# A change to a kernel

A Trainium2 kernel in raw Bass. Each change is traced through the code before it is run; then its result is given, and at the end why.

## The inputs

From the reference program:

~~~python
D_MODEL = 1024
BATCH = 1
SEQ = 256
DEPTH = 2
D_MIX = D_MODEL
RET_HEADS = 4
RET_HEAD_DIM = 128
RET_WIDTH = RET_HEADS * RET_HEAD_DIM
RET_CHUNK = 128
GDN_HEADS = 4
GDN_HEAD_DIM = 128
GDN_WIDTH = GDN_HEADS * GDN_HEAD_DIM
GDN_CHUNK = 64
CONV_K = 5
D_FF = 2816
MEM_LEN = 256
XATTN_HEADS = 4
XATTN_HEAD_DIM = D_MODEL // XATTN_HEADS
ROPE_BASE = 10000.0
NORM_EPS = 1e-6
N_SUBLAYERS = 4
IN_COLS = 4 * RET_WIDTH + 4 * GDN_WIDTH + 4 * GDN_HEADS
IN_SPLITS = (RET_WIDTH, 2 * RET_WIDTH, 3 * RET_WIDTH, 4 * RET_WIDTH,
             4 * RET_WIDTH + 3 * GDN_WIDTH, 4 * RET_WIDTH + 4 * GDN_WIDTH,
             4 * RET_WIDTH + 4 * GDN_WIDTH + 2 * GDN_HEADS)
DEPTH_2 = 1
SSM_EXPAND = 2
SSM_D_INNER = SSM_EXPAND * D_MODEL
SSM_HEAD_DIM = 64
SSM_N_HEADS = SSM_D_INNER // SSM_HEAD_DIM
SSM_N_GROUPS = 4
SSM_D_STATE = 128
SSM_CONV = 4
SSM_CHUNK = 128
SSM_CONV_DIM = SSM_D_INNER + 2 * SSM_N_GROUPS * SSM_D_STATE
ATT_HEAD_DIM = 128
ATT_HEADS_PER_GROUP = 4
def setup_inputs(seed=0):
    out = dict(first_inputs(seed))
    for name, value in second_inputs(seed + 1).items():
        if name != "x":
            out[name + "_2"] = value
    return out
def setup_inputs(seed=0):
    import zlib
    import numpy as np
    out = dict(_drawn_inputs(seed))
    spreads = {}
    factors = {'gdn_norm': 3.676,
     'norm_mix_2': 3.123,
     'b_gate_2': 22.393,
     'conv_b_2': 8.0,
     'd_skip_2': 30.528,
     'ssm_norm_2': 5.119,
     'norm_ffn_2': 3.335}
    for name, (base, spread) in spreads.items():
        noise = np.random.default_rng([zlib.crc32(name.encode()), seed]).standard_normal(out[name].shape)
        drawn = base * np.exp(spread * noise) if base else spread * noise
        out[name] = __import__('jax').numpy.asarray(drawn.astype(out[name].dtype))
    for name, factor in factors.items():
        out[name] = (out[name] * factor).astype(out[name].dtype)
    return out
~~~

## The kernel

This version passes the check below. Parts that the changes do not touch are left out, as marked.

~~~python
from contextlib import ExitStack
import numpy as np
import concourse.bass as bass
from concourse import mybir
F32 = mybir.dt.float32
F32R = mybir.dt.float32r
I32 = mybir.dt.int32
AF = mybir.ActivationFunctionType
ALU = mybir.AluOpType
AX = mybir.AxisListType.X
P = 128
SEQ = 256
NT = SEQ // P
D = 1024
KT = D // P
# ... lines 16 to 19 left out
EPS = 1e-6
UNIT = 2048
RING = 3
LAYER_UNITS = 102
FFN_UNITS = 3 * CH
# ... lines 25 to 29 left out
TWO_PI = 2.0 * np.pi
C_IDENT, C_ONES, C_UI, C_LI = 0, 128, 256, 384
C_REL = 512
C_INV = 1024
C_LEN = 1032
# ... lines 35 to 65 left out
    half = np.arange(64, dtype=np.float32)
    inv = (np.float32(10000.0) ** (-half / np.float32(64))).astype(np.float32)
    ang = (np.arange(SEQ, dtype=np.float32)[None, :] * inv[:, None]).astype(np.float64)
# ... lines 69 to 74 left out
    def count(self, name, k=1):
        self.n[name] = self.n.get(name, 0) + k
        return self.value(name, self.n[name])
    def skip(self, name, k=1):
        self.n[name] = self.n.get(name, 0) + k
    def value(self, name, value):
        return value if self.i is None else self.i * self.per[name] + value
# ... lines 82 to 87 left out
        self.before = dict(self.p.n)
# ... lines 89 to 102 left out
def build(nc, a, out, stop=99, dump=None):
    ctx = ExitStack()
    with ctx:
        def sb(name, shape, dt=F32):
            return ctx.enter_context(nc.sbuf_tensor(name, shape, dt))
        sems = {}
# ... lines 109 to 112 left out
        sems = Sems()
        raw = [sb(f"raw{i}", [P, UNIT]) for i in range(RING)]
# ... lines 115 to 117 left out
        uT = [sb("uT_hi", [P, KT, SEQ], F32R), sb("uT_lo", [P, KT, SEQ], F32R)]
        mT = [sb("memT_hi", [P, KT, SEQ], F32R), sb("memT_lo", [P, KT, SEQ], F32R)]
        hT = [sb("hT_hi", [P, 4, SEQ], F32R), sb("hT_lo", [P, 4, SEQ], F32R)]
        rows = sb("rows", [P, 3, D])
        cst = sb("cst", [P, C_LEN])
        lvl = sb("lvl", [P, 7 * P], mybir.dt.bfloat16)
        msk4 = sb("msk4", [P, 4, P], mybir.dt.bfloat16)
        small = sb("small", [P, 488])
        st = sb("st", [P, 64])
        A = 15616
        arena = sb("arena", [P, A])
        bank = [ctx.enter_context(nc.psum_tensor(f"bank{i}", [P, 512], F32)) for i in range(8)]
        ident = cst[:, C_IDENT:C_IDENT + P]
        ones = cst[:, C_ONES:C_ONES + P]
        UI = cst[:, C_UI:C_UI + P]
        LI = cst[:, C_LI:C_LI + P]
        def view(off, *dims):
            n = int(np.prod(dims))
            v = arena[:, off:off + n]
            if len(dims) == 2:
                return v.rearrange("p (a b) -> p a b", a=dims[0])
            if len(dims) == 3:
                return v.rearrange("p (a b c) -> p a b c", a=dims[0], b=dims[1])
# ... lines 141 to 146 stand in the diff
        memx = view(11312, NT, D)
        cin = view(0, 12, 260)
        sq = view(0, 8, 256)
# ... lines 150 to 170 left out
        cosT = sb("cosT", [P, SEQ])
        sinT = sb("sinT", [P, SEQ])
# ... lines 173 to 187 left out
        ysb = view(13568, NT, D)
# ... lines 189 to 198 left out
        Z_DT, Z_AL, Z_DS, Z_CW, Z_CB, Z_BG, Z_WD = 0, 32, 64, 96, 192, 216, 232
# ... lines 200 to 205 left out
        @block.sync
# ... lines 207 to 217 stand in the diff
                    sp.dma_start(raw[s][:], a["w"][i * RING + (RING + s)]).then_inc(sems[f"raw_landed{s}"], 16)
            sp.wait_ge(sems["out_ready"], 1)
            sp.dma_start(out[0].rearrange("(t p) d -> p t d", p=P), x[:]).then_inc(sems["stored"], 16)
            sp.wait_ge(sems["stored"], 16)
        @block.gpsimd
        def _(pool):
# ... lines 224 to 230 left out
        def _(act):
            p = Prog(act)
            state = {"split": 0, "row": 0}
            def fn(o, i, f, **k):
                return act.activation(o, i, f, **k)
# ... lines 236 to 243 left out
                        act.wait_ge(sems["unit_done"], p.value("unit_done", n - RING + 1))
# ... lines 245 to 248 left out
            def row():
                r = state["row"]
                if r < N_ROWS:
# ... lines 252 to 270 stand in the diff
                for n, b in enumerate(banks):
# ... lines 272 to 286 stand in the diff
                    fn(sg[q], bank[4 + 2 * q][:, :], AF.Silu).then_inc(sems["silu_gate"], 1)
                    split()
                    act.wait_ge(sems["ff_product"], p.count("ff_product"))
                    fn(hT[0][:, 2 * q:2 * q + 2, :], hb[q].rearrange("p (a b) -> p a b", a=2), AF.Copy)\
# ... lines 291 to 303 stand in the diff
                       "ff_product": 2}
                s0 = state["split"]
                with p.loop((CH - 5) // 2, per):
                    chunk(3, u0 + 8)
                    chunk(4, u0 + 11)
                state["split"] = s0 + 6 * ((CH - 5) // 2)
# ... lines 310 to 348 stand in the diff
                m0 = base + FFN_UNITS
                split_to(m0)
                act.wait_ge(sems["conv_pad"], p.count("conv_pad"))
                for j in range(6):
                    act.wait_ge(sems["unit_done"], p.value("unit_done", m0 + j + 1))
                    fn(cin[:, 2 * j:2 * j + 2, 2:258], bank[j][:, :].rearrange("p (a b) -> p a b", a=2), AF.Copy)\
                        .then_inc(sems["conv_in"], 1)
# ... lines 356 to 359 left out
                    act.wait_ge(sems["unit_done"], p.value("unit_done", u + 1))
# ... lines 361 to 370 left out
                    act.wait_ge(sems["unit_done"], p.value("unit_done", u + 1))
# ... lines 372 to 387 left out
                for g in range(3):
# ... lines 389 to 391 left out
                    if g < 2:
                        fn(sq[:, 4 * g:4 * g + 4, :], cout[:, 4 * g:4 * g + 4, :], AF.Square).then_inc(sems["squares"], 1)
                    else:
                        fn(st[:, 50:51], cout[:, 8, 0:1], AF.Copy).then_inc(sems["v_ready"], 1)
# ... lines 396 to 409 stand in the diff
                for j in range(4):
                    u = m0 + 16 + j
                    split_to(u)
                    act.wait_ge(sems["unit_done"], p.value("unit_done", u + 1))
# ... lines 414 to 419 left out
                for pair in range(2):
# ... lines 421 to 427 left out
                    for l in range(1, 7):
                        for s in range(2):
                            act.wait_ge(sems[f"act_bank{4 * s}"], p.count(f"act_bank{4 * s}"))
                            fn(G[s][0], bank[4 * s][:, :].rearrange("p (a b) -> p a b", a=4), AF.Copy)\
                                .then_inc(sems[f"act_read{4 * s}"], 1)
                    for s in range(2):
                        act.wait_ge(sems[f"act_bank{4 * s + 1}"], p.count(f"act_bank{4 * s + 1}"))
# ... lines 435 to 441 stand in the diff
                    act.wait_ge(sems["unit_done"], p.value("unit_done", u + 1))
                    fn(vx[:, :, j * 256:(j + 1) * 256], bank[j][:, :].rearrange("p (a b) -> p a b", a=2), AF.Copy)\
                        .then_inc(sems[f"act_read{j}"], 1)
# ... lines 445 to 455 stand in the diff
                for j in range(4):
                    u = m0 + 28 + j
                    split_to(u)
                    act.wait_ge(sems["unit_done"], p.value("unit_done", u + 1))
# ... lines 460 to 462 left out
                for h in range(HEADS):
                    act.wait_ge(sems["xmax"], p.count("xmax"))
                    for t in range(NT):
                        r = fn(px[h % 2][:, t, :], bank[4 + h % 2][:, t * 256:(t + 1) * 256], AF.Exp, scale=1.0 / 16,
                               bias=st[:, 2 * h + t + 12:2 * h + t + 13], accum_out=st[:, 2 * h + t + 20:2 * h + t + 21])
                    r.then_inc(sems["xexp"], 1)
                    act.wait_ge(sems[f"act_bank{6 + h % 2}"], p.count(f"act_bank{6 + h % 2}"))
                    fn(pxT[h % 2], bank[6 + h % 2][:, :].rearrange("p (a b) -> p a b", a=2), AF.Copy)\
                        .then_inc(sems[f"act_read{6 + h % 2}"], 1)
                    act.wait_ge(sems[f"act_bank{h % 2}"], p.count(f"act_bank{h % 2}"))
                    fn(uT[0][:, 2 * h:2 * h + 2, :], bank[h % 2][:, :].rearrange("p (a b) -> p a b", a=2), AF.Copy)\
# ... lines 474 to 483 stand in the diff
                row()
                last = ffn(base + 69)
# ... lines 486 to 492 stand in the diff
                return bank[b][:, :].rearrange("p (a b) -> p a b", a=2)
# ... lines 494 to 500 stand in the diff
            row()
# ... lines 502 to 509 left out
            for g in range(SSM_GROUPS):
# ... lines 511 to 513 left out
                    act.wait_ge(sems["unit_done"], p.value("unit_done", u + j + 1))
                    fn(cin2[:, 2 * j:2 * j + 2, 3:259], half2(2 + j), AF.Copy).then_inc(sems["conv_in"], 1)
                for j in range(2):
                    split_to(u + 3 + j)
                    act.wait_ge(sems["unit_done"], p.value("unit_done", u + 4 + j))
# ... lines 519 to 534 left out
                for hp in range(4):
                    act.wait_ge(sems["ssm_arg"], p.count("ssm_arg"))
                    fn(Eb[hp % 2], Eb[hp % 2], AF.Exp).then_inc(sems["ssm_decay"], 1)
# ... lines 538 to 544 stand in the diff
                for j in range(9):
                    g, kind = j // 3, j % 3
                    split_to(u + j)
                    act.wait_ge(sems["unit_done"], p.value("unit_done", u + j + 1))
# ... lines 549 to 559 left out
                for hh in range(2):
                    o = 48 * hh
                    gf = gat[:, :, :].rearrange("p a b -> p (a b)")
                    for g in range(3):
                        act.wait_ge(sems["att_max"], p.count("att_max"))
                        for t in range(NT):
                            c = o + 2 * g + t
                            r = fn(Pb[hh][:, g, t, :], Pb[hh][:, g, t, :], AF.Exp, bias=gf[:, c:c + 1],
                                   accum_out=gf[:, c + 6:c + 7])
# ... lines 569 to 578 left out
            for j in range(8):
                u = b2 + 38 + j
                split_to(u)
                act.wait_ge(sems["unit_done"], p.value("unit_done", u + 1))
                for q in range(2):
                    i = 2 * j + q
                    r = fn(gates[:, i, :], bank[j][:, q * SEQ:(q + 1) * SEQ], AF.Sigmoid,
                           bias=small[:, Z_BG + i:Z_BG + i + 1])
# ... lines 587 to 591 left out
            act.wait_ge(sems["mixed"], p.count("mixed"))
# ... lines 593 to 599 stand in the diff
            last = ffn(b2 + 60)
# ... lines 601 to 607 stand in the diff
            state = {"row": 0}
            tt, ts, stt = dve.tensor_tensor, dve.tensor_scalar, dve.scalar_tensor_tensor
# ... lines 610 to 613 left out
                return rows[:, r % 3, :]
# ... lines 615 to 621 stand in the diff
                    dve.wait_ge(sems["hi_part"], p.count("hi_part"))
# ... lines 623 to 640 stand in the diff
                    dve.wait_ge(sems["unit_done"], p.value("unit_done", g + 2))
                    tt(hb[q], sg[q], bank[5 + 2 * q][:, :], ALU.mult).then_inc(sems["ff_product"], 1)
                    dve.drain()
                    dve.wait_ge(sems["h_hi"], p.count("h_hi"))
# ... lines 645 to 650 stand in the diff
                    chunk(3, u0 + 8)
# ... lines 652 to 692 stand in the diff
# ... lines 693 to 696 left out
                m0 = base + FFN_UNITS
# ... lines 698 to 712 left out
                        dve.wait_ge(sems["conv_in"], p.count("conv_in"))
# ... lines 714 to 728 left out
                dve.tensor_copy(gat[:, :, 16:24], ab[:, :, 8:16]).then_inc(sems["dve_read0"], 1)
# ... lines 730 to 755 left out
                for t in range(NT):
# ... lines 757 to 770 left out
                    dve.tensor_reduce(st[:, 12 + 4 * t:16 + 4 * t], sqt, AX, ALU.add).then_inc(sems["ret_sq"], 1)
                for t in range(NT):
# ... lines 773 to 779 stand in the diff
# ... lines 780 to 789 left out
                tt(gat[:, :, 40:48], bc[:, :, 8:16], gat[:, :, 24:32], ALU.subtract).then_inc(sems["dve_read0"], 1)
# ... lines 791 to 889 left out
# ... lines 890 to 903 stand in the diff
                prenorm(x)
                lo_parts(uT, (4, 5, 6, 7))
                for h in range(HEADS):
# ... lines 907 to 916 left out
                    for t in range(NT):
                        r = ts(px[h % 2][:, t, :], px[h % 2][:, t, :], den[:, t:t + 1], None, ALU.mult)
                    r.then_inc(sems["xprob"], 1)
# ... lines 920 to 932 stand in the diff
# ... lines 933 to 944 left out
                .then_inc(sems["dve_read0"], 1)
# ... lines 946 to 961 left out
            for g in range(SSM_GROUPS):
                dve.wait_ge(sems["conv_in"], p.count("conv_in", 3))
# ... lines 964 to 979 left out
                dve.tensor_copy(btok, bank[0][:, 256:384]).then_inc(sems["dve_read0"], 1)
# ... lines 981 to 1020 left out
                for c in range(2):
                    tt(ysb[:, c, yc], ytmp[:, c, :], zg[:, c, :], ALU.mult).then_inc(sems["y_raw"], 1)
# ... lines 1023 to 1029 stand in the diff
            gf = gat[:, :, :].rearrange("p a b -> p (a b)")
# ... lines 1031 to 1086 left out
                dve.wait_ge(sems["unit_done"], p.value("unit_done", b2 + 46 + 2 * c + 2))
# ... lines 1088 to 1092 left out
                dve.wait_ge(sems["unit_done"], p.value("unit_done", b2 + 54 + n // 2 + 1))
# ... lines 1094 to 1098 left out
            for n in range(4):
                dve.wait_ge(sems["hi_part"], p.count("hi_part"))
                if n == 0:
                    dve.drain()
# ... lines 1103 to 1110 stand in the diff
                        r.then_inc(sems[("bank_added", "x_ready")[h]], 1)
            add_banks(b2 + 59)
            prenorm(x)
            lo_parts(uT, (4, 5, 6, 7))
# ... lines 1115 to 1121 stand in the diff
        def _(pe):
            p = Prog(pe)
            state = {"unit": 0}
            last_reader = {}
            def acquire(b, reader):
                if reader is None:
                    return
                if b in last_reader:
                    pe.wait_ge(sems[last_reader[b]], p.count(last_reader[b]))
                last_reader[b] = f"{reader}_read{b}" if reader in ("act", "dve") else reader
# ... lines 1132 to 1135 left out
            def unit():
                s = state["unit"] % RING
# ... lines 1138 to 1148 stand in the diff
                r.then_inc(sems["unit_done"], 1)
            def proj_tok(b, reader, src):
# ... lines 1151 to 1158 left out
                r.then_inc(sems["unit_done"], 1)
            def proj_rows(src, k0, first, last):
                w = unit()
                for t in range(NT):
                    for h in range(2):
                        if first:
                            acquire(2 * t + h, "dve")
                        for k in range(2):
                            c = slice(k * D + h * 512, k * D + (h + 1) * 512)
# ... lines 1168 to 1196 stand in the diff
                gate_up(0)
                down(1)
                for b in range(4, 8):
                    del last_reader[b]
                with p.loop((CH - 3) // 2, {"w_lo": 6, "h_lo": 2}):
                    for q in range(2):
                        proj_T(6 - 2 * q, None, src)
                        proj_T(7 - 2 * q, None, src)
                        down(q)
                state["unit"] += 6 * ((CH - 3) // 2 - 1)
                down(0, last=True)
# ... lines 1208 to 1222 stand in the diff
                    proj_tok(b, "tok_out", uT)
# ... lines 1224 to 1390 left out
                        r.then_inc(sems[f"dve_bank{4 * s}"], 1)
# ... lines 1392 to 1406 stand in the diff
                def xscores(h):
# ... lines 1408 to 1438 left out
                for j in range(4):
                    proj_rows(uT, 2 * j, j == 0, j == 3)
# ... lines 1441 to 1447 stand in the diff
            transposes(ub, (4, 5, 6, 7), "u_ready")
# ... lines 1449 to 1458 left out
            for g in range(SSM_GROUPS):
# ... lines 1460 to 1470 left out
                pe.wait_ge(sems["conv_in"], p.count("conv_in", 3))
                pe.wait_ge(sems["tok_out"], p.count("tok_out", 2))
# ... lines 1473 to 1479 stand in the diff
                    ck = slice(c * P, (c + 1) * P)
# ... lines 1481 to 1520 left out
            for pr in range(2):
# ... lines 1522 to 1541 left out
                for hh in range(2):
# ... lines 1543 to 1559 left out
                    r.then_inc(sems[f"act_bank{3 * hh}"], 1)
            for j in range(8):
                proj_T(j, "gates_out", uT)
# ... lines 1563 to 1569 stand in the diff
                    w = unit()
                    for q in range(2):
# ... lines 1572 to 1574 left out
                        src = (mT, uT)[half]
# ... lines 1576 to 1579 left out
                    r.then_inc(sems["unit_done"], 1)
# ... lines 1581 to 1590 left out
                r.then_inc(sems["unit_done"], 1)
            pe.wait_ge(sems["mixed_lo"], p.count("mixed_lo", 4))
            for j in range(4):
                proj_rows(uT, 2 * j, j == 0, j == 3)
# ... lines 1595 to 1601 stand in the diff
    f = {k: np.asarray(t) for k, t in v.items()}
# ... lines 1603 to 1615 left out
    def ffn(g, u, d):
        cols(g[:, 0:256])
        cols(u[:, 0:256])
        for c in range(1, CH):
            cols(g[:, c * 256:(c + 1) * 256])
            cols(u[:, c * 256:(c + 1) * 256])
            rws(d[(c - 1) * 256:c * 256])
        rws(d[(CH - 1) * 256:])
# ... lines 1624 to 1700 left out
~~~

## The check

Each version is built for the chip and then run in the instruction-level simulator with its race detector on. The run must end, and the outputs must be finite and agree with the reference within bounds. A version can fail by a data race, a semaphore race, a deadlock, NaN or inf, wrong values, a read of memory that it has not written, or a refusal by the build. The simulator fills memory that was never written with NaN and refuses most reads of bytes that still belong to an earlier tile.

## Change 1, to the kernel above

~~~diff
--- before.py
+++ after.py
@@ -141,6 +141,9 @@
             return v
         sg = [view(0 + 512 * i, 512) for i in range(2)]
         hb = [view(1024 + 512 * i, 512) for i in range(2)]
+        posi = view(13360, 256).bitcast(I32)
+        turns, angle = view(13616, 256), view(13872, 256)
+        lvl_f32 = view(14128, 7 * P)
         ub = view(6192, NT, D)
         tmpn = view(8240, NT, D)
         junk = view(10288, D)
@@ -207,11 +210,12 @@
         def _(sp):
             p = Prog(sp)
             sp.dma_start(x[:], a["x"]).then_inc(sems["x_in"], 16)
+            sp.dma_start(raw[0][:], a["w"][0]).then_inc(sems["raw_landed0"], 16)
             sp.dma_start(cst[:], a["cst"]).then_inc(sems["cst_in"], 16)
-            sp.dma_start(view(0, 256).bitcast(I32), a["pos"].to_broadcast((P, SEQ))).then_inc(sems["pos_in"], 16)
-            sp.dma_start(view(2048, 7 * P), a["lvl"]).then_inc(sems["lvl_in"], 16)
-            for s in range(RING):
+            for s in range(1, RING):
                 sp.dma_start(raw[s][:], a["w"][s]).then_inc(sems[f"raw_landed{s}"], 16)
+            sp.dma_start(posi, a["pos"].to_broadcast((P, SEQ))).then_inc(sems["pos_in"], 16)
+            sp.dma_start(lvl_f32, a["lvl"]).then_inc(sems["lvl_in"], 16)
             with p.loop(n_units // RING - 1, {"w_lo": RING}) as i:
                 for s in range(RING):
                     sp.wait_ge(sems["w_lo"], p.count("w_lo"))
@@ -252,19 +256,15 @@
                     act.dma_start(rows[:, r % 3, :], a["rows"][r:r + 1, :].to_broadcast((P, D)))\
                         .then_inc(sems[f"row_landed{r % 3}"], 16)
                 state["row"] += 1
-            def rstd_cols(o, i, n):
+            def root(o, i, n, eps=None):
                 act.drain()
-                fn(o, i, AF.Ln, scale=1.0 / n, bias=EPS_AP(i))
-                act.drain()
-                return fn(o, o, AF.Exp, scale=-0.5)
-            def EPS_AP(i):
-                return st[:, 60:61]
-            def prenorm(src, ready, u_last):
+                return fn(o, i, AF.Sqrt, scale=1.0 / n, bias=st[:, 60:61] if eps is None else eps)
+            def prenorm(src, ready):
                 for t in range(NT):
                     if ready:
                         act.wait_ge(sems[ready], p.count(ready))
                     fn(junk[:, :], src[:, t, :], AF.Square, accum_out=st[:, t:t + 1])
-                    rstd_cols(st[:, t:t + 1], st[:, t:t + 1], D).then_inc(sems["rstd"], 1)
+                    root(st[:, t:t + 1], st[:, t:t + 1], D).then_inc(sems["rms"], 1)
             def hi_parts(dst, banks, u_last=None, k0=0):
                 if u_last is not None:
                     act.wait_ge(sems["unit_done"], p.value("unit_done", u_last + 1))
@@ -272,15 +272,21 @@
                     act.wait_ge(sems[f"act_bank{b}"], p.count(f"act_bank{b}"))
                     fn(dst[0][:, k0 + 2 * n:k0 + 2 * n + 2, :], bank[b][:, :].rearrange("p (a b) -> p a b", a=2), AF.Copy)\
                         .then_inc(sems["hi_part"], 1)
-            def postnorm(u_last):
-                act.wait_ge(sems["unit_done"], p.value("unit_done", u_last + 1))
+            def postnorm(u_last, half):
+                fn(st[:, 62:63], st[:, 60:61], AF.Sqrt)
                 for t in range(NT):
+                    if t == 0:
+                        act.wait_ge(sems["first_rows"], p.count("first_rows"))
+                    else:
+                        act.wait_ge(sems["unit_done"], p.value("unit_done", u_last + 1))
                     for h in range(2):
-                        fn(junk[:, h * 512:(h + 1) * 512], bank[2 * t + h][:, :], AF.Square, accum_out=st[:, 4 + h:5 + h])
+                        fn(junk[:, h * 512:(h + 1) * 512], bank[2 * t + h][:, :], AF.Square,
+                           accum_out=st[:, 4 + 2 * t + h:5 + 2 * t + h])
                     act.drain()
-                    fn(st[:, 2 + t:3 + t], st[:, 4:5], AF.Identity, bias=st[:, 5:6])
-                    rstd_cols(st[:, 2 + t:3 + t], st[:, 2 + t:3 + t], D).then_inc(sems["rstd"], 1)
-            def ffn(u0):
+                    fn(st[:, 2 + t:3 + t], st[:, 4 + 2 * t:5 + 2 * t], AF.Identity, bias=st[:, 5 + 2 * t:6 + 2 * t])
+                    root(st[:, 2 + t:3 + t], st[:, 2 + t:3 + t], D * half * half,
+                         st[:, 60:61] if half == 1.0 else st[:, 61:62]).then_inc(sems["rms"], 1)
+            def ffn(u0, between=None):
                 def chunk(c, g):
                     q = c % 2
                     act.wait_ge(sems["unit_done"], p.value("unit_done", g + 1))
@@ -291,13 +297,14 @@
                         .then_inc(sems["h_hi"], 1)
                     split(2)
                 split_to(u0)
-                chunk_first = u0
                 act.wait_ge(sems["unit_done"], p.value("unit_done", u0 + 1))
                 fn(sg[0], bank[4][:, :], AF.Silu).then_inc(sems["silu_gate"], 1)
                 split()
                 act.wait_ge(sems["ff_product"], p.count("ff_product"))
                 fn(hT[0][:, 0:2, :], hb[0].rearrange("p (a b) -> p a b", a=2), AF.Copy).then_inc(sems["h_hi"], 1)
                 split()
+                if between:
+                    between()
                 chunk(1, u0 + 2)
                 chunk(2, u0 + 5)
                 per = {"unit_done": 6, "raw_landed0": 32, "raw_landed1": 32, "raw_landed2": 32,
@@ -310,39 +317,41 @@
                 chunk(CH - 2, u0 + 3 * (CH - 2) - 1)
                 chunk(CH - 1, u0 + 3 * (CH - 1) - 1)
                 return u0 + 32
+            for _ in range(2):
+                row()
+            act.dma_start(memx, a["mem"]).then_inc(sems["mem_in"], 16)
             act.dma_start(small[:, 0:S_LEN], a["small"][0]).then_inc(sems["small_in"], 16)
-            act.dma_start(memx, a["mem"]).then_inc(sems["mem_in"], 16)
-            for _ in range(3):
-                row()
+            row()
             act.wait_ge(sems["eps_set"], p.count("eps_set"))
             act.wait_ge(sems["x_in"], 16)
-            act.wait_ge(sems["angle"], p.count("angle"))
-            fn(cosT[:, :], view(1024, 256), AF.Sin, scale=0.5)
-            fn(sinT[:, :], view(1024, 256), AF.Sin)
-            act.drain()
-            fn(cosT[:, :], cosT[:, :], AF.Square)
-            act.drain()
-            fn(cosT[:, :], cosT[:, :], AF.Copy, scale=-2.0, bias=1.0).then_inc(sems["trig"], 1)
+            def memory_norm():
+                act.wait_ge(sems["mem_in"], p.count("mem_in", 16))
+                prenorm(memx, None)
+                hi_parts(mT, (0, 1, 2, 3))
+                row()
             for L in range(DEPTH):
                 base = L * LAYER_UNITS
-                prenorm(x, "x_ready" if L else None, None)
+                prenorm(x, "x_ready" if L else None)
                 split_to(base)
                 hi_parts(uT, (4, 5, 6, 7))
                 row()
                 if L:
                     row()
-                if L:
                     act.dma_start(memx, a["mem"]).then_inc(sems["mem_in"], 16)
-                act.wait_ge(sems["mem_in"], p.count("mem_in", 16))
-                prenorm(memx, None, None)
-                hi_parts(mT, (0, 1, 2, 3))
-                row()
-                last = ffn(base)
+                last = ffn(base, memory_norm)
+                if L == 0:
+                    act.wait_ge(sems["angle"], p.count("angle"))
+                    fn(cosT[:, :], angle, AF.Sin, scale=0.5)
+                    fn(sinT[:, :], angle, AF.Sin)
+                    act.drain()
+                    fn(cosT[:, :], cosT[:, :], AF.Square)
+                    act.drain()
+                    fn(cosT[:, :], cosT[:, :], AF.Copy, scale=-2.0, bias=1.0).then_inc(sems["trig"], 1)
                 split_to(last)
-                postnorm(last)
+                postnorm(last, 0.5)
                 if stop == 0:
                     return
-                prenorm(x, "x_ready", None)
+                prenorm(x, "x_ready")
                 hi_parts(uT, (4, 5, 6, 7))
                 row()
                 row()
@@ -396,14 +405,15 @@
                 for j in range(4):
                     b = 4 + j
                     act.wait_ge(sems[f"act_bank{b}"], p.count(f"act_bank{b}"))
+                    fn(sq[:, 2 * j:2 * j + 2, :], bank[b][:, :].rearrange("p (a b) -> p a b", a=2), AF.Ln, bias=st[:, 60:61])\
+                        .then_inc(sems[f"act_read{b}"], 1)
+                act.drain()
+                for j in range(4):
                     o = sq[:, 2 * j:2 * j + 2, :]
-                    fn(o, bank[b][:, :].rearrange("p (a b) -> p a b", a=2), AF.Ln, bias=st[:, 60:61])\
-                        .then_inc(sems[f"act_read{b}"], 1)
-                    act.drain()
                     fn(o, o, AF.Exp, scale=-0.5).then_inc(sems["l2_scale"], 1)
                 for t in range(NT):
                     act.wait_ge(sems["ret_sq"], p.count("ret_sq"))
-                    rstd_cols(st[:, 12 + 4 * t:16 + 4 * t], st[:, 12 + 4 * t:16 + 4 * t], P).then_inc(sems["ret_rstd"], 1)
+                    root(st[:, 12 + 4 * t:16 + 4 * t], st[:, 12 + 4 * t:16 + 4 * t], P).then_inc(sems["ret_rms"], 1)
                 for j in range(4):
                     act.wait_ge(sems[f"act_bank{j}"], p.count(f"act_bank{j}"))
                     fn((ktok if j < 2 else vtok)[:, j % 2, :], bank[j][:, :], AF.Copy).then_inc(sems[f"act_read{j}"], 1)
@@ -435,7 +445,7 @@
                         fn(G[s][2][:, 0:2, :], bank[4 * s + 1][:, 0:256].rearrange("p (a b) -> p a b", a=2), AF.Copy)\
                             .then_inc(sems[f"act_read{4 * s + 1}"], 1)
                 act.wait_ge(sems["gdn_sq"], p.count("gdn_sq"))
-                rstd_cols(st[:, 20:28], st[:, 20:28], P).then_inc(sems["gdn_rstd"], 1)
+                root(st[:, 20:28], st[:, 20:28], P).then_inc(sems["gdn_rms"], 1)
                 for j in range(4):
                     u = m0 + 20 + j
                     split_to(u)
@@ -445,11 +455,11 @@
                 hi_parts(uT, (4, 5, 6, 7))
                 last = m0 + 27
                 split_to(last)
-                postnorm(last)
+                postnorm(last, 1.0)
                 if stop == 1:
                     split(n_units - state["split"])
                     return
-                prenorm(x, "x_ready", None)
+                prenorm(x, "x_ready")
                 hi_parts(uT, (4, 5, 6, 7))
                 row()
                 row()
@@ -474,10 +484,10 @@
                         .then_inc(sems["hi_part"], 1)
                 last = m0 + 35
                 split_to(last)
-                postnorm(last)
+                postnorm(last, 1.0)
                 if stop == 2:
                     return
-                prenorm(x, "x_ready", None)
+                prenorm(x, "x_ready")
                 split_to(base + 69)
                 hi_parts(uT, (4, 5, 6, 7))
                 row()
@@ -486,7 +496,7 @@
                 if L == 0:
                     act.dma_start(small[:, 0:S_LEN], a["small"][1]).then_inc(sems["small_in"], 16)
                 split_to(last)
-                postnorm(last)
+                postnorm(last, 0.5)
                 if stop == 3:
                     return
             def half2(b):
@@ -494,7 +504,7 @@
             act.dma_start(small[:, 0:Z_LEN], a["small2"]).then_inc(sems["small_in"], 16)
             act.dma_start(cosT[:, :], a["rope"][:, 0:SEQ]).then_inc(sems["rope_in"], 16)
             act.dma_start(sinT[:, :], a["rope"][:, SEQ:2 * SEQ]).then_inc(sems["rope_in"], 16)
-            prenorm(x, "x_ready", None)
+            prenorm(x, "x_ready")
             split_to(b2)
             hi_parts(uT, (4, 5, 6, 7))
             row()
@@ -538,7 +548,7 @@
                 for t in range(NT):
                     act.wait_ge(sems["y_raw"], p.count("y_raw"))
                     fn(junk2, ysb[:, t, (g % 2) * 512:(g % 2 + 1) * 512], AF.Square, accum_out=st[:, 10 + t:11 + t])
-                    rstd_cols(st[:, 10 + t:11 + t], st[:, 10 + t:11 + t], 512).then_inc(sems["y_rstd"], 1)
+                    root(st[:, 10 + t:11 + t], st[:, 10 + t:11 + t], 512).then_inc(sems["y_rms"], 1)
             for pr in range(2):
                 u = b2 + 20 + 9 * pr
                 rot = 0
@@ -593,7 +603,7 @@
             for n in range(4):
                 fn(uT[0][:, 2 * n:2 * n + 2, :], mixed[:, 2 * n:2 * n + 2, :], AF.Copy).then_inc(sems["hi_part"], 1)
             split_to(b2 + 59)
-            prenorm(x, "x_ready", None)
+            prenorm(x, "x_ready")
             split_to(b2 + 60)
             hi_parts(uT, (4, 5, 6, 7))
             row()
@@ -601,7 +611,7 @@
             for t in range(NT):
                 act.wait_ge(sems["x_ready"], p.count("x_ready"))
                 fn(junk[:, :], x[:, t, :], AF.Square, accum_out=st[:, t:t + 1])
-                rstd_cols(st[:, t:t + 1], st[:, t:t + 1], D).then_inc(sems["rstd"], 1)
+                root(st[:, t:t + 1], st[:, t:t + 1], D).then_inc(sems["rms"], 1)
         @block.vector
         def _(dve):
             p = Prog(dve)
@@ -615,7 +625,9 @@
             def prenorm(src):
                 w = use_row()
                 for t in range(NT):
-                    dve.wait_ge(sems["rstd"], p.count("rstd"))
+                    dve.wait_ge(sems["rms"], p.count("rms"))
+                    dve.reciprocal(st[:, t:t + 1], st[:, t:t + 1])
+                    dve.drain()
                     stt(ub[:, t, :], src[:, t, :], st[:, t:t + 1], w, ALU.mult, ALU.mult).then_inc(sems["u_ready"], 1)
             def lo_parts(dst, banks):
                 for n, b in enumerate(banks):
@@ -623,18 +635,21 @@
                     k = slice(2 * n, 2 * n + 2)
                     tt(dst[1][:, k, :], bank[b][:, :].rearrange("p (a b) -> p a b", a=2), dst[0][:, k, :].bitcast(F32),
                        ALU.subtract).then_inc(sems[f"dve_read{b}"], 1)
-            def postnorm(u_last, half):
+            def postnorm(u_last):
                 w = use_row()
-                dve.wait_ge(sems["unit_done"], p.value("unit_done", u_last + 1))
                 for t in range(NT):
-                    dve.wait_ge(sems["rstd"], p.count("rstd"))
+                    if t == 0:
+                        dve.wait_ge(sems["first_rows"], p.count("first_rows"))
+                    else:
+                        dve.wait_ge(sems["unit_done"], p.value("unit_done", u_last + 1))
                     for h in range(2):
                         c = slice(h * 512, (h + 1) * 512)
-                        stt(tmpn[:, t, c], bank[2 * t + h][:, :], st[:, 2 + t:3 + t], w[:, c], ALU.mult, ALU.mult)\
-                            .then_inc(sems[f"dve_read{2 * t + h}"], 1)
-                    dve.drain()
-                    stt(x[:, t, :], tmpn[:, t, :], half, x[:, t, :], ALU.mult, ALU.add).then_inc(sems["x_ready"], 1)
-            def ffn(u0):
+                        tt(tmpn[:, t, c], bank[2 * t + h][:, :], w[:, c], ALU.mult).then_inc(sems[f"dve_read{2 * t + h}"], 1)
+                    dve.wait_ge(sems["rms"], p.count("rms"))
+                    dve.reciprocal(st[:, 2 + t:3 + t], st[:, 2 + t:3 + t])
+                    dve.drain()
+                    stt(x[:, t, :], tmpn[:, t, :], st[:, 2 + t:3 + t], x[:, t, :], ALU.mult, ALU.add).then_inc(sems["x_ready"], 1)
+            def ffn(u0, between=None):
                 def chunk(c, g):
                     q = c % 2
                     dve.wait_ge(sems["silu_gate"], p.count("silu_gate"))
@@ -645,6 +660,8 @@
                     tt(hT[1][:, 2 * q:2 * q + 2, :], hb[q].rearrange("p (a b) -> p a b", a=2),
                        hT[0][:, 2 * q:2 * q + 2, :].bitcast(F32), ALU.subtract).then_inc(sems["h_lo"], 1)
                 chunk(0, u0)
+                if between:
+                    between()
                 chunk(1, u0 + 2)
                 chunk(2, u0 + 5)
                 with p.loop((CH - 3) // 2, {"unit_done": 6, "silu_gate": 2, "h_hi": 2}):
@@ -652,41 +669,47 @@
                     chunk(4, u0 + 11)
                 return u0 + 32
             dve.memset(st[:, 60:61], EPS)
+            dve.memset(st[:, 61:62], 4 * EPS)
             dve.memset(st[:, 0:60], 0.0).then_inc(sems["eps_set"], 1)
             dve.wait_ge(sems["x_in"], p.count("x_in", 16))
-            dve.wait_ge(sems["cst_in"], p.count("cst_in", 16))
-            dve.wait_ge(sems["pos_in"], p.count("pos_in", 16))
-            posi = view(0, 256).bitcast(I32)
-            ang, kk = view(1024, 256), view(1280, 256)
-            dve.tensor_copy(kk, posi)
-            dve.drain()
-            ts(ang, kk, cst[:, C_INV:C_INV + 1], None, ALU.mult)
-            dve.drain()
-            ts(kk, ang, float(1.0 / TWO_PI), 12582912.0, ALU.mult, ALU.add)
-            dve.drain()
-            ts(kk, kk, 12582912.0, None, ALU.subtract)
-            dve.drain()
-            c1 = 6.28125
-            c2 = float(np.float32(np.round((TWO_PI - c1) * 2 ** 20) / 2 ** 20))
-            c3 = float(np.float32(TWO_PI - c1 - c2))
-            for c in (c1, c2, c3):
-                stt(ang, kk, -c, ang, ALU.mult, ALU.add)
+            def rotary_angles():
+                dve.wait_ge(sems["cst_in"], p.count("cst_in", 16))
+                dve.wait_ge(sems["pos_in"], p.count("pos_in", 16))
+                dve.tensor_copy(turns, posi)
                 dve.drain()
-            ts(ang, ang, float(np.float32(3.1415925)), float(np.float32(-3.1415925)), ALU.min, ALU.max)\
-                .then_inc(sems["angle"], 1)
-            for i, m in enumerate((UI, UI, LI, LI)):
-                dve.tensor_copy(msk4[:, i, :], m)
-            dve.wait_ge(sems["lvl_in"], p.count("lvl_in", 16))
-            dve.tensor_copy(lvl[:, :], view(2048, 7 * P))
-            dve.wait_ge(sems["trig"], p.count("trig"))
-            ts(sinT[:, :], sinT[:, :], cst[:, C_INV + 1:C_INV + 2], None, ALU.mult)
+                ts(angle, turns, cst[:, C_INV:C_INV + 1], None, ALU.mult)
+                dve.drain()
+                ts(turns, angle, float(1.0 / TWO_PI), 12582912.0, ALU.mult, ALU.add)
+                dve.drain()
+                ts(turns, turns, 12582912.0, None, ALU.subtract)
+                dve.drain()
+                c1 = 6.28125
+                c2 = float(np.float32(np.round((TWO_PI - c1) * 2 ** 20) / 2 ** 20))
+                c3 = float(np.float32(TWO_PI - c1 - c2))
+                for c in (c1, c2, c3):
+                    stt(angle, turns, -c, angle, ALU.mult, ALU.add)
+                    dve.drain()
+                ts(angle, angle, float(np.float32(3.1415925)), float(np.float32(-3.1415925)), ALU.min, ALU.max)\
+                    .then_inc(sems["angle"], 1)
+                for i, m in enumerate((UI, UI, LI, LI)):
+                    dve.tensor_copy(msk4[:, i, :], m)
+                dve.wait_ge(sems["lvl_in"], p.count("lvl_in", 16))
+                dve.tensor_copy(lvl[:, :], lvl_f32)
+            def memory_norm():
+                prenorm(memx)
+                lo_parts(mT, (0, 1, 2, 3))
+            def memory_norm_and_tables():
+                memory_norm()
+                rotary_angles()
             for L in range(DEPTH):
                 base = L * LAYER_UNITS
                 prenorm(x)
                 lo_parts(uT, (4, 5, 6, 7))
-                prenorm(memx)
-                lo_parts(mT, (0, 1, 2, 3))
-                postnorm(ffn(base), 0.5)
+                last = ffn(base, memory_norm if L else memory_norm_and_tables)
+                if L == 0:
+                    dve.wait_ge(sems["trig"], p.count("trig"))
+                    ts(sinT[:, :], sinT[:, :], cst[:, C_INV + 1:C_INV + 2], None, ALU.mult)
+                postnorm(last)
                 if stop == 0:
                     dve.drain().then_inc(sems["out_ready"], 1)
                     return
@@ -773,7 +796,9 @@
                     ot = rt[t].rearrange("p a b -> p (a b)").rearrange("p (h d) -> p h d", h=4)
                     if t == 0:
                         dve.wait_ge(sems["tok_out"], p.count("tok_out", 6))
-                    dve.wait_ge(sems["ret_rstd"], p.count("ret_rstd"))
+                    dve.wait_ge(sems["ret_rms"], p.count("ret_rms"))
+                    dve.reciprocal(st[:, 12 + 4 * t:16 + 4 * t], st[:, 12 + 4 * t:16 + 4 * t])
+                    dve.drain()
                     tt(ot, ot, st[:, 12 + 4 * t:16 + 4 * t][:, :, None].to_broadcast((P, 4, P)), ALU.mult)
                     dve.drain()
                     tt(osb[:, t, 0:512], osb[:, t, 0:512], rt[t].rearrange("p a b -> p (a b)"), ALU.mult)\
@@ -890,14 +915,15 @@
                 dve.tensor_reduce(st[:, 20:28], k8, AX, ALU.add).then_inc(sems["gdn_sq"], 1)
                 gn = small[:, S_GN:S_GN + P][:, None, :].to_broadcast((P, 8, P))
                 tt(v8, v8, gn, ALU.mult)
-                dve.wait_ge(sems["gdn_rstd"], p.count("gdn_rstd"))
+                dve.wait_ge(sems["gdn_rms"], p.count("gdn_rms"))
+                dve.reciprocal(st[:, 20:28], st[:, 20:28])
                 dve.drain()
                 tt(v8, v8, st[:, 20:28][:, :, None].to_broadcast((P, 8, P)), ALU.mult)
                 dve.drain()
                 for t in range(NT):
                     tt(osb[:, t, 512:1024], osb[:, t, 512:1024], vtok[:, t, :], ALU.mult).then_inc(sems["mix_ready"], 1)
                 lo_parts(uT, (4, 5, 6, 7))
-                postnorm(m0 + 27, 1.0)
+                postnorm(m0 + 27)
                 if stop == 1:
                     dve.drain().then_inc(sems["out_ready"], 1)
                     return
@@ -920,13 +946,13 @@
                     dve.wait_ge(sems["hi_part"], p.count("hi_part"))
                     tt(uT[1][:, 2 * h:2 * h + 2, :], bank[h % 2][:, :].rearrange("p (a b) -> p a b", a=2),
                        uT[0][:, 2 * h:2 * h + 2, :].bitcast(F32), ALU.subtract).then_inc(sems[f"dve_read{h % 2}"], 1)
-                postnorm(m0 + 35, 1.0)
+                postnorm(m0 + 35)
                 if stop == 2:
                     dve.drain().then_inc(sems["out_ready"], 1)
                     return
                 prenorm(x)
                 lo_parts(uT, (4, 5, 6, 7))
-                postnorm(ffn(base + 69), 0.5)
+                postnorm(ffn(base + 69))
                 if stop == 3:
                     dve.drain().then_inc(sems["out_ready"], 1)
                     return
@@ -1023,7 +1049,9 @@
                 if g % 2 == 0:
                     w = use_row()
                 for c in range(2):
-                    dve.wait_ge(sems["y_rstd"], p.count("y_rstd"))
+                    dve.wait_ge(sems["y_rms"], p.count("y_rms"))
+                    dve.reciprocal(st[:, 10 + c:11 + c], st[:, 10 + c:11 + c])
+                    dve.drain()
                     stt(ysb[:, c, yc], ysb[:, c, yc], st[:, 10 + c:11 + c], w[:, yc], ALU.mult, ALU.mult)\
                         .then_inc(sems["y_ready"], 1)
             dve.wait_ge(sems["amask_in"], p.count("amask_in", 16))
@@ -1103,8 +1131,11 @@
                 k = slice(2 * n, 2 * n + 2)
                 tt(uT[1][:, k, :], mixed[:, k, :], uT[0][:, k, :].bitcast(F32), ALU.subtract).then_inc(sems["mixed_lo"], 1)
             def add_banks(u_last):
-                dve.wait_ge(sems["unit_done"], p.value("unit_done", u_last + 1))
                 for t in range(NT):
+                    if t == 0:
+                        dve.wait_ge(sems["first_rows"], p.count("first_rows"))
+                    else:
+                        dve.wait_ge(sems["unit_done"], p.value("unit_done", u_last + 1))
                     for h in range(2):
                         c = slice(h * 512, (h + 1) * 512)
                         r = tt(x[:, t, c], bank[2 * t + h][:, :], x[:, t, c], ALU.add)
@@ -1115,7 +1146,9 @@
             add_banks(ffn(b2 + 60))
             w = use_row()
             for t in range(NT):
-                dve.wait_ge(sems["rstd"], p.count("rstd"))
+                dve.wait_ge(sems["rms"], p.count("rms"))
+                dve.reciprocal(st[:, t:t + 1], st[:, t:t + 1])
+                dve.drain()
                 r = stt(x[:, t, :], x[:, t, :], st[:, t:t + 1], w, ALU.mult, ALU.mult)
             r.then_inc(sems["out_ready"], 1)
         @block.tensor
@@ -1138,11 +1171,15 @@
                 pe.wait_ge(sems["w_lo"], p.count("w_lo"))
                 state["unit"] += 1
                 return whi[s], wlo[s]
-            def proj_T(b, reader, src):
+            def proj_T(b, reader, src, arriving=()):
                 acquire(b, reader)
                 w = unit()
                 for j in range(2):
                     for k in range(KT):
+                        if arriving and j == 0 and k % 2 == 0 and arriving[k // 2] != b:
+                            n = arriving[k // 2]
+                            pe.wait_ge(sems[f"dve_read{n}"], p.count(f"dve_read{n}"))
+                            del last_reader[n]
                         c = slice(k * 256 + j * P, k * 256 + (j + 1) * P)
                         r = mm3(bank[b][:, j * SEQ:(j + 1) * SEQ], (w[0][:, c], w[1][:, c]),
                                 (src[0][:, k, :], src[1][:, k, :]), k == 0, k == KT - 1)
@@ -1168,29 +1205,35 @@
                             tk = slice(t * P, (t + 1) * P)
                             r = mm3(bank[2 * t + h][:, :], (src[0][:, k0 + k, tk], src[1][:, k0 + k, tk]),
                                     (w[0][:, c], w[1][:, c]), first and k == 0, last and k == 1)
+                        if last and t == 0 and h == 1:
+                            r.then_inc(sems["first_rows"], 1)
                 r.then_inc(sems["unit_done"], 1)
-            def transposes(src, banks, ready, count=NT):
-                pe.wait_ge(sems[ready], p.count(ready, count))
-                for n, b in enumerate(banks):
-                    acquire(b, "dve")
-                    for k in range(2):
-                        for t in range(NT):
+            def transposes(src, banks, ready, counts=(1, 1)):
+                for t in range(NT):
+                    pe.wait_ge(sems[ready], p.count(ready, counts[t]))
+                    for n, b in enumerate(banks):
+                        if t == 0:
+                            acquire(b, "dve")
+                        for k in range(2):
                             f = (2 * n + k) * P
                             r = pe.transpose(bank[b][:, k * SEQ + t * P:k * SEQ + (t + 1) * P], src[:, t, f:f + P], ident)
-                    r.then_inc(sems[f"act_bank{b}"], 1)
+                        if t == NT - 1:
+                            r.then_inc(sems[f"act_bank{b}"], 1)
             def split_ready(banks=(4, 5, 6, 7)):
                 for b in banks:
                     pe.wait_ge(sems[f"dve_read{b}"], p.count(f"dve_read{b}"))
                     del last_reader[b]
-            def ffn(src):
-                def gate_up(q):
-                    proj_T(4 + 2 * q, "silu_gate", src)
+            def ffn(src, between=None):
+                def gate_up(q, arriving=()):
+                    proj_T(4 + 2 * q, "silu_gate", src, arriving)
                     proj_T(5 + 2 * q, "ff_product", src)
                 def down(q, first=False, last=False):
                     pe.wait_ge(sems["h_lo"], p.count("h_lo"))
                     proj_rows(hT, 2 * q, first, last)
-                gate_up(0)
+                gate_up(0, (4, 5, 6, 7))
                 gate_up(1)
+                if between:
+                    between()
                 down(0, first=True)
                 for b in (4, 5):
                     del last_reader[b]
@@ -1208,15 +1251,12 @@
             pe.wait_ge(sems["cst_in"], 16)
             for L in range(DEPTH):
                 transposes(ub, (4, 5, 6, 7), "u_ready")
-                transposes(ub, (0, 1, 2, 3), "u_ready")
-                split_ready()
-                ffn(uT)
+                ffn(uT, lambda: transposes(ub, (0, 1, 2, 3), "u_ready"))
                 if stop == 0:
                     return
                 transposes(ub, (4, 5, 6, 7), "u_ready")
-                split_ready()
                 for j in range(6):
-                    proj_T(j, "conv_in", uT)
+                    proj_T(j, "conv_in", uT, () if j else (4, 5, 6, 7))
                 for b in (6, 7, 0, 1):
                     proj_T(b, "dve", uT)
                 for b in (2, 3, 4, 5, 6, 7):
@@ -1392,15 +1432,15 @@
                 for j in range(4):
                     proj_tok(j, "act", mT)
                 transposes(osb, (4, 5, 6, 7), "mix_ready")
-                split_ready()
                 for j in range(4):
+                    pe.wait_ge(sems[f"dve_read{4 + j}"], p.count(f"dve_read{4 + j}"))
+                    del last_reader[4 + j]
                     proj_rows(uT, 2 * j, j == 0, j == 3)
                 if stop == 1:
                     return
                 transposes(ub, (4, 5, 6, 7), "u_ready")
-                split_ready()
                 for j in range(4):
-                    proj_T(j, "act", uT)
+                    proj_T(j, "act", uT, () if j else (4, 5, 6, 7))
                 for j in range(4):
                     pe.wait_ge(sems[f"act_read{j}"], p.count(f"act_read{j}"))
                     del last_reader[j]
@@ -1441,7 +1481,6 @@
                 if stop == 2:
                     return
                 transposes(ub, (4, 5, 6, 7), "u_ready")
-                split_ready()
                 ffn(uT)
                 if stop == 3:
                     return
@@ -1473,7 +1512,7 @@
                 for b in range(2, 7):
                     del last_reader[b]
                 if g == 2:
-                    transposes(ysb, (0, 1, 2, 3), "y_ready", 4)
+                    transposes(ysb, (0, 1, 2, 3), "y_ready", (3, 1))
                 pe.wait_ge(sems["conv_silu"], p.count("conv_silu"))
                 acquire(0, "dve")
                 for c in range(2):
@@ -1563,7 +1602,7 @@
             pe.wait_ge(sems["gates_out"], p.count("gates_out", 8))
             for b in range(8):
                 del last_reader[b]
-            transposes(ysb, (0, 1, 2, 3), "y_ready", 4)
+            transposes(ysb, (0, 1, 2, 3), "y_ready", (3, 1))
             split_ready((0, 1, 2, 3))
             for c in range(4):
                 for half in range(2):
@@ -1595,7 +1634,6 @@
             for b in range(4):
                 del last_reader[b]
             transposes(ub, (4, 5, 6, 7), "u_ready")
-            split_ready()
             ffn(uT)
 _ORDER = []
 def pack(v):
~~~

### Trace

1. Hunks in order.
- Arena: new `posi` 13360–13616, `turns` 13616–13872, `angle` 13872–14128, `lvl_f32` 14128–15024.
- SP: loads reordered, new targets.
- ACT: `rstd_cols` becomes `root` (Sqrt), `rstd` becomes `rms`. `postnorm` gains a Sqrt into `st[:, 62:63]`, a `first_rows` wait, per-tile columns 4..7, `half` folded into scale and bias.
- ACT `ffn`: `between` hook runs `memory_norm`; trig moves behind the first `ffn`; Ln and Exp loops split.
- DVE: `reciprocal` plus drain after each `*rms` wait. `postnorm` multiplies the banks by `w` before the `rms` wait. `memset` of column 61; rotary block moves into `between`; `add_banks` waits `first_rows`.
- PE: `proj_T(arriving)`, `first_rows` increment, `transposes` per tile, `split_ready` mostly removed, memory transposes inside `ffn`.

2. Arena views. `memx = view(11312, NT, D)` ends at 11312 + 2048 = 13360, where `posi` starts. `lvl_f32` ends at 14128 + 896 = 15024, below A = 15616. `ysb` at 13568 overlaps these views but is written only in the second model, long after `trig`. SP writes `posi` and `lvl_f32`; DVE reads them after `pos_in` and `lvl_in`. Views on lines 150–198 are left out.

3. Arithmetic. For half = 0.5, `root` gives sqrt(ss/(D·0.25) + 4·EPS) = 2·sqrt(ss/D + EPS). Its reciprocal is 0.5·rstd, and `x = tmpn·that + x` with `tmpn = bank·w` equals the old formula. Column 61 is set by `dve.memset(st[:, 61:62], 4 * EPS)`, issued ahead of the memset carrying `eps_set`, which ACT waits on. The Trainium skill, ScalarE: Activation LUTs, gives sqrt a loose budget and a measured 58 ULP on [1,2), small in fp32. Each DVE reciprocal is followed by `dve.drain()` before use.

4. `first_rows` counts. PE adds 1 at `last and t == 0 and h == 1` of every closing `proj_rows`: four per layer (two FFNs, mixer, cross-attention), 8 in all, then two in the second model. ACT waits 1..8; DVE waits 1..8 in `postnorm`, then 9 and 10 in `add_banks`. The counts agree.

5. `transposes` counts. `u_ready` rises once per tile, so (1, 1) matches. For `y_ready` two groups give increments in the order (g, c) = (0,0), (0,1), (1,0), (1,1). Tile 0 needs the third, tile 1 the fourth, which is `(3, 1)`.

6. `arriving` on banks 4..7. `proj_T(4, "silu_gate", src, (4,5,6,7))`: `acquire(4)` finds `dve_read4` left by the transposes and waits for it, so `uT[1][:, 0:2]` exists and bank 4 is free. At k = 0, `arriving[0] == b` skips; k = 2, 4, 6 wait `dve_read5`, `6`, `7` and delete the entries. Each counter advances once, as `split_ready` did. For b = 0 all four waits fire at k = 0, 2, 4, 6. Every slice of `uT` is read behind its own wait.

7. Does the `between` hook deadlock? PE runs units u0..u0+3, then waits `u_ready` for memx. If each `split` feeds one unit in order, ACT has issued split u0, u0+1, u0+2 before `between()`: `chunk(1, u0+2)` splits 1+2 and must supply u0+3..u0+5? The old flow needs unit g+1 = u0+3 finished before `ff_product` of chunk 1, and `chunk(1)` calls `split()` once before that wait, so u0+3 may be split inside chunk 1, after `memory_norm`. ACT's `hi_parts(mT)` waits `act_bank0`, which PE gives only after unit u0+3.

8. Resolving step 7 with the steady loop. `chunk(2, u0+5)` waits `unit_done >= u0+6`, so unit u0+5 is already split on entry. Chunk 1 splits three units, so on entry to chunk 1 the last split unit is u0+2 at least; had it been exactly u0+2, chunk 1 would split u0+3 (up 1), u0+4 (down 0), u0+5 (gate 2). That fits the interleaving exactly: one split before the product wait, two after. Chunk 0 likewise enters with u0 split by `split_to(u0)`, splits u0+1 before `ff_product`, then u0+2. Whether `split_to` runs ahead of u0 is decided on lines 236–248, which are left out; line 244 only shows a wait on `unit_done >= n - RING + 1`, allowing up to two units of lead. The tail bounds it: with no lead, chunk CH-1 = 10 at g = u0+29 would split u0+30, u0+31, u0+32, ending exactly at `last = u0 + 32`, and `split_to(last)` follows. The lead is not fixed by the printed lines, so this cycle stays possible and unproven.

9. `postnorm`, t = 0, banks 0 and 1. ACT: `act.wait_ge(first_rows)`, then `fn(junk..., bank[2*t+h], AF.Square, ...)`. DVE: `dve.wait_ge(first_rows)`, then `tt(tmpn[:, t, c], bank[2*t+h], w[:, c], ALU.mult)`. The old code held DVE's bank read behind `rstd`, which ACT raised after its Squares. The new code places `dve.wait_ge(sems["rms"])` after both `tt`. Is anything else between them? `use_row()` waits for the row; at L = 0 `trig` precedes ACT's Squares. No line orders ACT's read of bank 0 against DVE's read of bank 0. The Trainium skill, PSUM — Partial Sum Buffer, states that a ScalarE read and a VectorE read on one bank and quadrant collide, reads against reads included, with wrong data. Both are released by the same increment, over all 128 partitions.

10. Same place, later writes. `dve_read{2t+h}` now rises from the early `tt`, without implying ACT has finished that bank. After `postnorm(m0+27)` and the others, PE's next writes to banks 0..3 come after `transposes(ub, ..., "u_ready")`, which follows `x_ready`, `rms` and so ACT's Squares. That write hazard closes; the read pair of step 9 remains, and repeats for t = 1 on banks 2 and 3 behind `unit_done`.

11. Other places. PE still writes banks 2, 3 while banks 0, 1 are read: different banks. In the first FFN of each layer, `down(0, first=True)` acquires banks 0..3 through `dve_read` from `lo_parts(mT)`. `ub` is overwritten by the memory prenorm after DVE's `lo_parts(uT)`, which follows the transposes. `st[:, 0:2]` reuse is behind `hi_parts` waits. Column 62 is write-only. The Exp loop follows `act.drain()`.

12. Weighing. Two candidates. The cycle of steps 7–8 would be met first, at the first FFN, if ACT has split only through u0+2 when it enters `memory_norm`; the split pattern of the printed chunks (1, 1, then 1+2) fits that case exactly, and `split_to(u)` directly before `unit_done >= u+1` elsewhere reads as splitting through u. It rests partly on left-out lines. The unordered ACT and DVE reads of banks 0..3 in `postnorm` are fully printed and hold on every schedule, though only reached if the FFN completes. Since the verdict rests on printed lines, the forecast is the PSUM bank conflict at the first `postnorm`, with the deadlock second.

Verdict before the run: it fails with a data race (chance of passing: 22 in 100).

### Result

The version failed with a data race.

~~~text
PsumBankConflict: PSUM bank conflict (core 0): DVE READ(bank0) and the earlier Activation READ(bank0) both use PSUM bank 0, partitions 0-31, and nothing orders them: the earlier instruction is Activation instruction #86 and engine DVE is only synchronized with Activation instructions through #84.
Prior Instruction I-300 : ACT Activation wait:S[first_rows]>=1 out=[dt.float32@arena_set+10288:[[15616, 128], [1, 512]], dt.float32@st_set+4:[[64, 128], [1, 1]]] in=[dt.float32@bank0_set:[[512, 128], [1, 512]], 0, 1, 0] func=ActivationFunctionType.Square 
Current Instruction I-2412 : DVE TensorTensor wait:S[first_rows]>=1 out=[dt.float32@arena_set+8240:[[15616, 128], [1, 512]]] in=[dt.float32@bank0_set:[[512, 128], [1, 512]], dt.float32@rows_set+2048:[[3072, 128], [1, 512]]] op=AluOpType.mult  update:S[dve_read0]++1
~~~

## Trying a fix

Step 9 found it: I-300 is its ACT Square (Activation #86), I-2412 its DVE `tt`, both reading bank 0 after `first_rows>=1`; DVE knows Activation only through #84. Each bank's multiply must wait for its Square. A per-bank increment covers banks 0 to 3, still ahead of `rms`.

~~~diff
--- before.py
+++ after.py
@@ -282,5 +282,5 @@
                     for h in range(2):
                         fn(junk[:, h * 512:(h + 1) * 512], bank[2 * t + h][:, :], AF.Square,
-                           accum_out=st[:, 4 + 2 * t + h:5 + 2 * t + h])
+                           accum_out=st[:, 4 + 2 * t + h:5 + 2 * t + h]).then_inc(sems["bank_squared"], 1)
                     act.drain()
                     fn(st[:, 2 + t:3 + t], st[:, 4 + 2 * t:5 + 2 * t], AF.Identity, bias=st[:, 5 + 2 * t:6 + 2 * t])
@@ -645,4 +645,5 @@
                     for h in range(2):
                         c = slice(h * 512, (h + 1) * 512)
+                        dve.wait_ge(sems["bank_squared"], p.count("bank_squared"))
                         tt(tmpn[:, t, c], bank[2 * t + h][:, :], w[:, c], ALU.mult).then_inc(sems[f"dve_read{2 * t + h}"], 1)
                     dve.wait_ge(sems["rms"], p.count("rms"))
~~~

Each `postnorm` gives four increments and four waits in the same bank order, outside any loop. Later increments come from the same engine after the counted ones, so they race with nothing. `dve_read` now also implies that ACT has left the bank, and `add_banks` has no ACT reader. The first FFN evidently reached its last unit. One more semaphore name is needed, likely made on demand as `first_rows` was. A later fault on left-out lines may remain hidden. Chance of passing: 80 in 100.

The patched version passed the check.

The run confirms that the first bank conflict is gone and that no other fault shows in the check; the patched version was not run on a chip. The patch cures the fault: each `tt` follows the Square of its own bank and still precedes the `rms` wait. It gives up the simultaneous reads of one bank, and DVE can no longer read a bank before ACT's Square of that bank. That `bank_squared` is made on demand was a guess at left-out lines; the build accepted it.

## Why change 1 failed

The rule is in the Trainium skill, PSUM — Partial Sum Buffer: two engines may not use one bank and quadrant at once, reads against reads included. In the passing kernel, DVE's bank read stood behind `rstd`, which ACT raised after its Squares and a drain. By that page a chip would raise `PSUM_COLLISION`, status 1004, where the two reads overlap in time, and colliding readers mostly get wrong data.

The trace in hindsight. Step 9 decided it. Steps 7 and 8 rested on the left-out `split` and `split_to`; step 12 leaned on a guess about how far `split_to(u)` splits. The run reached the first `postnorm`, so the suspected cycle at `memory_norm` did not occur in the first `ffn`, and the patched version passed with that hook untouched. On step 7's premise of one unit per `split`, ACT had therefore split past u0+2 when it entered `memory_norm`, so step 8's account of chunk 0 without a lead and step 12's reading of `split_to(u)` as splitting through u do not hold there. The repeat for t = 1 on banks 2 and 3, named in step 10, is not in the message; the `bank_squared` wait covers it. Step 2 rested on unprinted views, and the range that it calls left out is too wide: `ysb`, on line 188, is printed.

To carry over. When a DVE read of a PSUM bank is moved ahead of a wait on ACT, check whether that wait was what kept it apart from ACT's read of the same bank. Accesses of two engines to one bank and quadrant, reads included, need an order between them, such as a semaphore, even when the same PE increment releases both.
